# A change to a kernel

A Trainium2 kernel in raw Bass. Each change is traced through the code before it is run; then its result is given, and at the end why.

## The inputs

From the reference program:

~~~python
D_MODEL = 1024
BATCH = 1
SEQ = 512
DEPTH = 2
GRID_W = 64
CTX_LEN = 256
MLA_HEADS = 8
MLA_Q_LORA = 256
MLA_KV_LORA = 128
MLA_NOPE = 64
MLA_ROPE = 32
MLA_V = 64
ROPE_BASE = 10000.0
ATTN_QUERY_BLOCK = 128
FNET_GROUPS = 4
FNET_GROUP_DIM = 128
FNET_WIDTH = FNET_GROUPS * FNET_GROUP_DIM
NAT_HEADS = 8
NAT_HEAD_DIM = 64
NAT_WIDTH = NAT_HEADS * NAT_HEAD_DIM
NAT_WIN_H = 8
NAT_WIN_W = 16
N_BRANCHES = 3
IN_SIZES = (MLA_Q_LORA, MLA_KV_LORA, MLA_ROPE, FNET_WIDTH, NAT_WIDTH, NAT_WIDTH, NAT_WIDTH, N_BRANCHES * D_MODEL)
IN_DIM = sum(IN_SIZES)
N_GROUPS = 4
EXPERTS_PER_GROUP = 8
N_EXPERTS = N_GROUPS * EXPERTS_PER_GROUP
TOP_K = 2
D_EXPERT = 512
MOE_BLOCK = 128
LN_EPS = 1e-6
kernel_name = 'hybrid_mla_fnet_natten_hmoe_dit'
~~~

The reference program's inputs, by name, type and shape:

~~~text
x: float32 [1, 512, 1024]
c: float32 [1, 1024]
ctx: float32 [1, 256, 1024]
c_ctx: float32 [1024]
w_ada: float32 [2, 1024, 6144]
b_ada: float32 [2, 6144]
w_in: float32 [2, 1024, 5536]
b_in: float32 [2, 5536]
q_norm_g: float32 [2, 256]
kv_norm_g: float32 [2, 128]
w_uq: float32 [2, 256, 768]
w_uk: float32 [2, 128, 512]
w_uv: float32 [2, 128, 512]
rpb: float32 [2, 8, 15, 31]
w_o_mla: float32 [2, 512, 1024]
w_o_fnet: float32 [2, 512, 1024]
w_o_nat: float32 [2, 512, 1024]
w_out: float32 [2, 1024, 1024]
b_out: float32 [2, 1024]
ln1_g: float32 [2, 1024]
ln1_b: float32 [2, 1024]
w_rg: float32 [2, 1024, 4]
b_rg: float32 [2, 4]
w_re: float32 [2, 1024, 32]
b_re: float32 [2, 32]
w_gate_e: float32 [2, 32, 1024, 512]
w_up_e: float32 [2, 32, 1024, 512]
w_down_e: float32 [2, 32, 512, 1024]
ln2_g: float32 [2, 1024]
ln2_b: float32 [2, 1024]
~~~

## The kernel

This version passes the check below. Parts that the changes do not touch are left out, as marked.

~~~python
from contextlib import ExitStack
import numpy as np
import concourse.bass as bass
from concourse import mybir
F32 = mybir.dt.float32
I32 = mybir.dt.int32
F32R = mybir.dt.float32r
ALU = mybir.AluOpType
ACT = mybir.ActivationFunctionType
AX_X = mybir.AxisListType.X
P = 128
D = 1024
DEPTH = 2
SEQ, CTX = 512, 256
TOK = SEQ + CTX
NTILES = TOK // P
CTX_TILES = CTX // P
KD = D // P
GRID_W = 64
ROWS = SEQ // GRID_W
Q_LORA, KV_LORA, ROPE, NOPE, VDIM, HEADS = 256, 128, 32, 64, 64, 8
QK = NOPE + ROPE
# ... lines 23 to 28 stand in the diff
COL_G = COL_F + 4 * WIDTH
NE, EG, NG = 32, 8, 4
FE = 512
MAXB = TOK // P
NX = (2 * TOK) // (P + 1)
RAW, RING = 6, 4
# ... lines 35 to 40 left out
MLA_SCALE = float(QK ** -0.5)
# ... lines 42 to 64 stand in the diff
    c[:, C_I4:C_I4 + NG] = np.arange(NG)
# ... lines 66 to 69 left out
    c[:NE, C_TOP:C_TOP + NE] = np.arange(NE)[:, None] <= np.arange(NE)[None, :]
# ... lines 71 to 77 stand in the diff
        r = NOPE + 16 * half
        for s, sign in ((0, -1.0), (8, 1.0)):
            c[r + s:r + s + 8, C_COS + CTX:C_COS + TOK] = np.cos(a)
# ... lines 81 to 87 stand in the diff
    tok = (np.arange(NTILES)[None, :] * P + i[:, None]).astype(np.int32)
    return c, np.concatenate(dft, 1).astype(np.float32), tok, np.zeros((P, SLOTS // P), np.int32)
def program(nc, a, out):
    cst_d, dft_d, tok_d, zero_d = a["cst"], a["dft"], a["tok"], a["zeros"]
    h_d = nc.dram_tensor("h_rows", [TOK, D], F32, kind="Internal").ap()
# ... lines 93 to 100 stand in the diff
        def sem(name):
            return ctx.enter_context(nc.semaphore(name))
# ... lines 103 to 105 left out
        def ar(kb, n, off=0):
            o = int(kb * KB) + off
            return A[:, o:o + n]
        def ar3(kb, x, y):
            return ar(kb, x * y).rearrange("p (a b) -> p a b", a=x)
        cst = sb("cst", [P, C_END])
        ident = cst[:, C_ID:C_ID + P]
        ones = cst[:, C_ONE:C_ONE + P]
        tri = cst[:, C_TRI:C_TRI + P]
        x_sb = sb("x_sb", [P, NTILES, D])
# ... lines 116 to 122 left out
        bT = sb("bT", [P, 40])
# ... lines 124 to 126 left out
        mv2 = sb("mv2", [P, NTILES, 2])
# ... lines 128 to 133 stand in the diff
        gT = sb("gT", [P, 3])
# ... lines 135 to 144 left out
        hT = ar3(32, KD, TOK)
        ofT = ar3(56, 4, TOK)
        nqT, nkT, nv = ar3(68, 4, TOK), ar3(80, 4, TOK), ar3(92, NTILES, 512)
# ... lines 148 to 157 left out
        bin_rows, rpb_z, mod_rows = ar(110, P), ar(110.5, P), ar(111, P)
        zeros = ar(165, 512)
        o_mla, o_nat = ar3(125, NTILES, 512), ar3(137, NTILES, 512)
        qT = [ar(0, TOK), ar(3, TOK)]
        kT = [ar(149, TOK), ar(152, TOK)]
        ta, tb = ar(6, 512), ar(8, 512)
        PR = [ar(12, TOK), ar(15, TOK)]
        PT = [ar3(18, NTILES, P), ar3(21, NTILES, P)]
        wuq = ar3(155, 2, HEADS * QK)
        wuqp = ar3(161, 2, HEADS * QK)
# ... lines 168 to 174 stand in the diff
        ghi, glo = [rd3(16, KD, P), rd3(20, KD, P)], [rd3(24, KD, P), rd3(28, KD, P)]
        def hT_lo(k):
            return hT_los[k // 4][:, k % 4, :]
        oT_mla, oT_nat = ar3(113, 4, TOK), ar3(92, 4, TOK)
# ... lines 179 to 206 left out
        slot = [ctx.enter_context(nc.psum_tensor(f"slot{n}", [P, 1024], F32)) for n in range(2)]
# ... lines 208 to 210 left out
        vec_taken = sem("vec_taken")
        act_taken = sem("act_taken")
# ... lines 213 to 216 left out
        consts_in, x_in = sem("consts_in"), sem("x_in")
# ... lines 218 to 220 left out
        rpb_zero, rpb_in, rep_out = sem("rpb_zero"), sem("rpb_in"), sem("rep_out")
# ... lines 222 to 227 left out
        nmax_ready = sem("nmax_ready")
# ... lines 229 to 234 stand in the diff
        norm_ready = sem("norm_ready")
# ... lines 236 to 243 left out
        hT_split = [sem("hT_upper"), sem("hT_lower")]
# ... lines 245 to 262 left out
        out_done = sem("out_done")
        block = ctx.enter_context(nc.Block())
        ENG = {}
        def barrier(name, eng):
            n = ENG.get(name, 0) + 1
            ENG[name] = n
            eng.drain().then_inc(bars[name], 1)
            for other, s in bars.items():
                if other != name:
                    eng.wait_ge(s, n)
        def qtiles(L):
# ... lines 274 to 280 stand in the diff
                if i < len(items):
                    steps.append(("score", i, *items[i]))
                if 1 <= i <= len(items):
                    steps.append(("turn", i - 1, *items[i - 1]))
                if i >= 2:
                    steps.append(("value", i - 2, *items[i - 2]))
                if i % per == 1 and i // per + 1 < HEADS:
# ... lines 288 to 294 stand in the diff
            base = 2 * NTILES * L + 3 * before(L)
            return base + {"h1": 0, "cq": NTILES, "s8": 2 * NTILES, "s12": 2 * NTILES + 2 * len(qtiles(L))}[stage]
        def first_norm(n):
# ... lines 298 to 303 stand in the diff
            return (2 * NTILES + 1) * L + 1 + {"h1": 0, "cq": NTILES}[stage]
# ... lines 305 to 309 left out
        vgroups, agroups, sgroups = [], [], []
# ... lines 311 to 318 left out
        def _(pe):
            st = {"g": 0, "chunk": 0, "s": 0}
            def vec(nv_min=0):
                n = len(vgroups)
                if n >= 2:
                    pe.wait_ge(vec_taken, n - 1)
                return vbank[n % 2]
            def act():
                n = len(agroups)
                if n >= 2:
                    pe.wait_ge(act_taken, n - 1)
                return abank[n % 2]
            def close(ins, lst):
                ins.then_inc(groups_done, 1)
                st["g"] += 1
                lst.append(st["g"])
# ... lines 335 to 361 left out
            for L in range(DEPTH):
# ... lines 363 to 439 left out
                pe.wait_ge(act_taken, len(agroups))
                pe.wait_ge(mla_in, 16 * NMLA * (L + 1))
                for t in range(NTILES):
                    ps = vec()
# ... lines 444 to 458 stand in the diff
                                    ps = vec()
# ... lines 460 to 468 left out
                            heads[h] = (len(vgroups), len(agroups))
# ... lines 470 to 490 stand in the diff
                            pe.wait_ge(probs_ready, ib + i + 1)
                            pr = PR[i % 2]
# ... lines 493 to 503 left out
                        if kind == "value":
                            _, i, h, t = step
# ... lines 506 to 527 stand in the diff
# ... lines 528 to 722 left out
        def _(dve):
            st = {"v": 0, "s": 0, "c": 0}
            def link(ins):
                st["c"] += 1
                ins.then_inc(chain, 1)
                dve.wait_ge(chain, st["c"])
            def take():
                n = st["v"]
                dve.wait_ge(groups_done, vgroups[n])
                st["v"] += 1
                return vbank[n % 2]
            def take_slot(k):
                dve.wait_ge(groups_done, sgroups[st["s"]])
                st["s"] += 1
                return slot[k]
# ... lines 738 to 746 left out
            def mod_chunk(j):
                ps = take()
                cols = slice(j * 512, (j + 1) * 512)
                dve.tensor_tensor(mod_sb[0:2, cols], ps[0:2, :], mod_sb[0:2, cols], ALU.add).then_inc(vec_taken, 1)
            def mod_end(L):
                dve.wait_ge(vec_taken, st["v"])
# ... lines 753 to 760 stand in the diff
            dve.wait_ge(consts_in, 16 * NCONST)
            dve.wait_ge(sig_ready, 1)
            dve.tensor_tensor(csT[:, :, :], csT[:, :, :], crow[:, :, :], ALU.mult).then_inc(cond_ready, 1)
            mod_begin(0)
# ... lines 765 to 771 stand in the diff
                moments(x_sb[:, 0, :], 0, mv).then_inc(stats_ready, 1)
                for t in range(NTILES):
                    if t + 1 < NTILES:
                        moments(x_sb[:, t + 1, :], t + 1, mv).then_inc(stats_ready, 1)
# ... lines 776 to 815 left out
                for t in range(NTILES):
# ... lines 817 to 829 stand in the diff
                                dve.wait_ge(vec_taken, st["v"] - 1)
                                dve.tensor_tensor(ta[0:QK, 0:nn], ps[0:QK, 0:nn],
                                                  cst[0:QK, C_COS + o:C_COS + o + nn], ALU.mult
                                                  ).then_inc(vec_taken, 1)
                                ps = take()
                                link(dve.tensor_tensor(tb[0:QK, 0:nn], ps[0:QK, 0:nn],
# ... lines 836 to 862 stand in the diff
                            ps = take()
                            dve.tensor_copy(PT[i % 2][:, 0:2, :].rearrange("p a b -> p (a b)"), ps[:, 0:256]
                                            ).then_inc(vec_taken, 1)
                            dve.wait_ge(probs_ready, ib + i + 1)
                            link(dve.reciprocal(rinv[:, i % 4:i % 4 + 1], rsum[:, i % 4:i % 4 + 1]))
# ... lines 868 to 878 stand in the diff
# ... lines 879 to 1099 left out
        def _(act):
            st = {"a": 0, "i": 0}
            def take():
                n = st["a"]
                act.wait_ge(groups_done, agroups[n])
                st["a"] += 1
                return abank[n % 2]
            act.wait_ge(consts_in, 16 * NCONST)
            act.activation(csT[:, :, :], crow[:, :, :], ACT.Sigmoid).then_inc(sig_ready, 1)
            for L in range(DEPTH):
                qt, qb = qtiles(L), qblocks(L)
                barrier("act", act)
                for t in range(NTILES):
                    c = 0 if t >= CTX_TILES else 1
                    for half in range(2):
                        ps = take()
                        for q in range(4):
                            k = 4 * half + q
                            last = act.activation(hT[:, k, t * P:(t + 1) * P], ps[:, q * P:(q + 1) * P], ACT.Identity,
                                                  bias=modT[:, c, k:k + 1], scale=modT[:, c, 8 + k:9 + k])
                        last.then_inc(act_taken, 1)
                for c, (name, dst, blocks) in enumerate((("f", fT, qb), ("nq", nqT, qb), ("nk", nkT, BLOCKS))):
                    for m in range(4):
# ... lines 1123 to 1130 stand in the diff
                                ps = take()
                                act.copy(XD[:, t, half * 512:(half + 1) * 512], ps[:, :]).then_inc(act_taken, 1)
                        for g in range(GROUPS):
                            for o, nn in qb:
                                ps = take()
                                act.copy(ofT[:, g, o:o + nn], ps[:, 0:nn]).then_inc(act_taken, 1)
                act.wait_ge(mla_in, 16 * NMLA * (L + 1))
                for t in range(NTILES):
                    ps = take()
                    for k in range(3):
                        last = act.activation(cnT[:, k, t * P:(t + 1) * P], ps[:, k * P:(k + 1) * P], ACT.Copy,
# ... lines 1142 to 1186 stand in the diff
                    if u >= 2:
                        act.wait_ge(groups_done, gate_used[SLICES * L + u - 2])
                    act.copy(ghi[u % 2], graw[u % GRAW]).then_inc(ghi_ready, 1)
# ... lines 1190 to 1315 left out
        def _(pool):
            st = {"r": 0, "p": 0, "sum": 0}
            nh = cst[:, C_NH:C_NH + 2]
            def link(ins):
                st["p"] += 1
                ins.then_inc(pchain, 1)
                pool.wait_ge(pchain, st["p"])
# ... lines 1323 to 1328 left out
            def deviation_and_shift(mean_var, dst, shift):
                pool.wait_ge(stats_ready, st["r"] + 1)
                link(pool.tensor_scalar(ptmp[:, 0:1], mean_var[:, 1:2], EPS, None, ALU.add))
                link(pool.tensor_tensor(dst, ptmp[:, 0:1], nh[:, 0:1], ALU.pow))
# ... lines 1333 to 1339 stand in the diff
                nq = len(qt)
# ... lines 1341 to 1360 left out
                for s in range(2):
                    for hf in range(2):
                        o, i = NOPE + 16 * hf + 8 * s, NOPE + 16 * hf + 8 * (1 - s)
# ... lines 1364 to 1370 stand in the diff
                    for b in range(3):
                        for m in range(4):
                            for o, nn in qb:
                                if b > 0:
                                    pool.wait_ge(vec_taken, gate_vec[GS(L) + n])
# ... lines 1376 to 1411 left out
                    ).then_inc(rows_got[i % 2], 16)
# ... lines 1413 to 1419 stand in the diff
                        pool.wait_ge(X["ids"], j * 16 + 16)
# ... lines 1421 to 1443 left out
        def _(sp):
# ... lines 1445 to 1461 left out
            def mod_loads(L):
                for v_ in range(2):
                    sp.dma_start(mod_sb[v_:v_ + 1, :], a["b_ada"][L].rearrange("(o n) -> o n", o=1)
                                 ).then_inc(ada_in, 16)
# ... lines 1466 to 1473 stand in the diff
# ... lines 1474 to 1480 left out
                for v_ in range(2):
# ... lines 1482 to 1489 stand in the diff
                sp.dma_start(slot_d[n].rearrange("(p c) o -> p (c o)", p=P), zero_d).then_inc(slots_zero, 16)
            mod_rest(0)
            for L in range(DEPTH):
# ... lines 1493 to 1508 stand in the diff
                broadcast(brq[:, 384:896], b_in[L, COL_NV:COL_NV + 512]).then_inc(mla_in, 16)
# ... lines 1510 to 1521 left out
# ... lines 1522 to 1538 stand in the diff
# ... lines 1539 to 1641 left out
                sp.wait_ge(X["y"], count * 16 + 16)
# ... lines 1643 to 1646 left out
# ... lines 1647 to 1656 stand in the diff
# ... lines 1657 to 1668 left out
~~~

## The check

Each version is built for the chip and then run in the instruction-level simulator with its race detector on. The run must end, and the outputs must be finite and agree with the reference within bounds. A version can fail by a data race, a semaphore race, a deadlock, NaN or inf, wrong values, a read of memory that it has not written, or a refusal by the build. The simulator fills memory that was never written with NaN and refuses most reads of bytes that still belong to an earlier tile.

## Change 1, to the kernel above

~~~diff
--- before.py
+++ after.py
@@ -23,6 +23,9 @@
 GROUPS, GDIM = 4, 128
 WIDTH = 512
 WIN_H, WIN_W = 8, 16
+BCOL = 8
+PAIRS = HEADS // 2
+RP = 86
 IN_DIM = Q_LORA + KV_LORA + ROPE + 4 * WIDTH + 3 * D
 COL_F = Q_LORA + KV_LORA + ROPE
 COL_NQ, COL_NK, COL_NV = COL_F + WIDTH, COL_F + 2 * WIDTH, COL_F + 3 * WIDTH
@@ -42,23 +45,23 @@
 NAT_SCALE = float(64 ** -0.5)
 NEG = -1.0e30
 BLOCKS = [(CTX, SEQ), (0, CTX)]
-C_ID, C_TRI, C_ONE, C_MASK, C_CSD = 0, 128, 256, 384, 448
-C_I4, C_I32, C_EBASE, C_BLK, C_J, C_TOP = 704, 708, 740, 772, 777, 777 + NX
+C_ID, C_TRI, C_ONE, C_CSD = 0, 128, 256, 384
+C_I4, C_I32, C_EBASE, C_BLK, C_J, C_TOP = 640, 644, 676, 708, 713, 713 + NX
 C_NH = C_TOP + 64
 C_COS = C_NH + 8
 C_SIN = C_COS + TOK
 C_END = C_SIN + TOK
 NCONST = 4
+def latent_order():
+    n = np.arange(SEQ)
+    b, r, j = n // (ROWS * BCOL), n // BCOL % ROWS, n % BCOL
+    return r * GRID_W + b * BCOL + j
 def shape_constants():
     c = np.zeros((P, C_END), np.float32)
     i = np.arange(P)
     c[:, C_ID:C_ID + P] = np.eye(P)
     c[:, C_TRI:C_TRI + P] = i[:, None] < i[None, :]
     c[:, C_ONE:C_ONE + P] = 1.0
-    col = np.arange(GRID_W)
-    start = np.clip(col - WIN_W // 2, 0, GRID_W - WIN_W)
-    inside = (col[None, :] >= start[:, None]) & (col[None, :] < start[:, None] + WIN_W)
-    c[:, C_MASK:C_MASK + GRID_W] = np.tile(np.where(inside, 0.0, NEG), (2, 1))
     ang = 2 * np.pi * np.outer(i, i) / GDIM
     c[:, C_CSD:C_CSD + GDIM] = np.cos(ang) / np.sqrt(GDIM)
     c[:, C_CSD + GDIM:C_CSD + 2 * GDIM] = np.sin(ang) / np.sqrt(GDIM)
@@ -71,7 +74,7 @@
     c[:NE, C_TOP + NE:C_TOP + 2 * NE] = np.arange(NE)[:, None] < np.arange(NE)[None, :]
     c[:, C_NH:C_NH + 8] = -0.5
     c[:QK, C_COS:C_COS + TOK] = 1.0
-    t = np.arange(SEQ)
+    t = latent_order()
     inv = np.power(np.float32(10000.0), -np.arange(8, dtype=np.float32) / 8)
     for half, pos in enumerate((t // GRID_W, t % GRID_W)):
         a = inv[:, None] * pos[None, :].astype(np.float32)
@@ -81,7 +84,7 @@
             c[r + s:r + s + 8, C_SIN + CTX:C_SIN + TOK] = sign * np.sin(a)
     dft = []
     for n in (SEQ, CTX):
-        k = np.arange(n)
+        k = latent_order() if n == SEQ else np.arange(n)
         a = 2 * np.pi * (np.outer(k, k) % n) / n
         m = np.stack([np.cos(a), -np.sin(a)]) / np.sqrt(n)
         dft.append(m.reshape(2, n // P, P, n).transpose(2, 0, 1, 3).reshape(P, -1))
@@ -93,8 +96,8 @@
     y_d = nc.dram_tensor("y_slots", [SLOTS, D], F32, kind="Internal").ap()
     slot_d = [nc.dram_tensor(f"slot_tok{n}", [SLOTS, 1], I32, kind="Internal").ap() for n in range(DEPTH)]
     mod_ds = [nc.dram_tensor(f"mod_rows{n}", [96, P], F32, kind="Internal").ap() for n in range(DEPTH)]
-    RW = 2 * GRID_W - 1
-    rep_d = nc.dram_tensor("rpb_rep", [HEADS * 15, GRID_W * RW], F32, kind="Internal").ap()
+    rpb_d = nc.dram_tensor("rpb_rows", [HEADS * 15, BCOL, RP], F32, kind="Internal").ap()
+    rep_d = nc.dram_tensor("rpb_rep", [HEADS, ROWS, ROWS, BCOL * (RP - 1)], F32, kind="Internal").ap()
     with ExitStack() as ctx:
         def sb(name, shape, dt=F32):
             return ctx.enter_context(nc.sbuf_tensor(name, shape, dt))
@@ -128,6 +131,9 @@
         rstd2 = sb("rstd2", [P, NTILES])
         nmr = sb("nmr", [P, NTILES, 2])
         nmx = sb("nmx", [P, 4])
+        nat_nmx = sb("nat_nmx", [P, 8])
+        nat_sum = sb("nat_sum", [P, 8])
+        nat_inv = sb("nat_inv", [P, 8])
         mxs = sb("mxs", [P, 4])
         rsum = sb("rsum", [P, 4])
         rinv = sb("rinv", [P, 4])
@@ -168,7 +174,12 @@
         wuk, wuv = ar(137, 512), ar(139, 512)
         wkrp = ar3(134, KD, QK)
         kpa, kpb = ar(144.5, 512), ar(146.5, 512)
-        bias = [ar(104, 896), ar(107.5, 896)]
+        KBIAS = (26, 104)
+        bias = [ar3(kb, 2 * ROWS, 96) for kb in KBIAS]
+        PRn = [ar(12, 1024), ar(16, 1024)]
+        PTn = [[ar3(kb, 4, P) for kb in two] for two in ((20, 22), (24, 110))]
+        def by_rows(w):
+            return w.rearrange("p (b r j) -> p r b j", r=ROWS, j=BCOL)
         hT_hi, hT_los = rd3(32, KD, TOK), [rd3(125, KD // 2, TOK), rd3(155, KD // 2, TOK)]
         hT_tmp = [rd3(149, 1, TOK), rd3(152, 1, TOK)]
         graw = [ar3(4 * r, KD, P) for r in range(GRAW)]
@@ -229,6 +240,8 @@
         probs_ready = sem("probs_ready")
         perm_ready = sem("perm_ready")
         bias_in = [sem("bias_in0"), sem("bias_in1")]
+        rows_out, nat_fill = sem("rpb_rows_out"), sem("bias_masked")
+        nat_max, nat_probs = sem("nat_max"), sem("nat_probs")
         bias_ready = sem("bias_ready")
         mod_out, mod_back = sem("mod_out"), sem("mod_back")
         pool_sum = sem("pool_sum")
@@ -274,7 +287,18 @@
             return list(range(NTILES)) if L < DEPTH - 1 else list(range(CTX_TILES, NTILES))
         def qblocks(L):
             return BLOCKS if L < DEPTH - 1 else BLOCKS[:1]
-        def schedule(L, nat):
+        def nat_schedule(L):
+            items = [(hp, t) for hp in range(PAIRS) for t in qtiles(L)]
+            steps = []
+            for i in range(len(items) + 2):
+                if i < len(items):
+                    steps.append(("score", i, *items[i]))
+                if 1 <= i <= len(items):
+                    steps.append(("turn", i - 1, *items[i - 1]))
+                if i >= 2:
+                    steps.append(("value", i - 2, *items[i - 2]))
+            return steps
+        def schedule(L):
             items = [(h, t) for h in range(HEADS) for t in qtiles(L)]
             per, steps = len(qtiles(L)), [("head", 0)]
             for i in range(len(items) + 2):
@@ -288,7 +312,7 @@
                     steps.append(("head", i // per + 1))
             return steps
         ITEMS = [HEADS * len(qtiles(L)) for L in range(DEPTH)]
-        IB = [0, 2 * ITEMS[0]]
+        IB = [0, ITEMS[0]]
         def before(L):
             return sum(len(qtiles(k)) for k in range(L))
         def RB(L, stage):
@@ -298,6 +322,8 @@
             return 2 * n if n else 1
         def second_norm(L, n):
             return min(2 * n + 3, 2 * len(qtiles(L)))
+        def NIB(L):
+            return PAIRS * before(L)
         def NB(L):
             return 3 * before(L)
         def ZB(L, stage):
@@ -444,15 +470,21 @@
                     last = pe.matmul(ps[:, 0:512], cnT[:, 2, t * P:(t + 1) * P], wuv[:, :], start=True, stop=True)
                     close(last, vgroups)
                 barrier("pe", pe)
-                def attention(nat):
-                    ib = IB[L] + (ITEMS[L] if nat else 0)
+                def finish_heads(src, count):
+                    pe.wait_ge(vec_taken, count)
+                    for t in qt:
+                        ps = act()
+                        for k in range(4):
+                            last = pe.transpose(ps[:, k * P:(k + 1) * P], src[:, t, k * P:(k + 1) * P], ident)
+                        close(last, agroups)
+                def latent_attention():
+                    ib = IB[L]
                     heads = {}
                     turned = {}
-                    if not nat:
-                        pe.wait_ge(perm_ready, 2 * L + 2)
-                    for step in schedule(L, nat):
+                    pe.wait_ge(perm_ready, 2 * L + 2)
+                    for step in schedule(L):
                         kind = step[0]
-                        if kind == "head" and not nat:
+                        if kind == "head":
                             h = step[1]
                             for o, nn in qb:
                                 for wq in (wuq, wuqp):
@@ -470,21 +502,15 @@
                         if kind == "score":
                             _, i, h, t = step
                             nk = TOK if t >= CTX_TILES else CTX
-                            if not nat:
-                                pe.wait_ge(vec_taken, heads[h][0])
-                                pe.wait_ge(act_taken, heads[h][1])
+                            pe.wait_ge(vec_taken, heads[h][0])
+                            pe.wait_ge(act_taken, heads[h][1])
                             if ib + i >= 2:
                                 pe.wait_ge(probs_ready, ib + i - 1)
                             s = slot[(ib + i) % 2]
-                            pr = slice(64 * (h % 2), 64 * (h % 2) + 64)
                             for o, nn in ((0, min(nk, 512)), (512, nk - 512)):
                                 if nn > 0:
-                                    if nat:
-                                        last = pe.matmul(s[:, o:o + nn], nqT[pr, h // 2, t * P:(t + 1) * P],
-                                                         nkT[pr, h // 2, o:o + nn], start=True, stop=True)
-                                    else:
-                                        last = pe.matmul(s[:, o:o + nn], qT[h % 2][0:QK, t * P:(t + 1) * P],
-                                                         kT[h % 2][0:QK, o:o + nn], start=True, stop=True)
+                                    last = pe.matmul(s[:, o:o + nn], qT[h % 2][0:QK, t * P:(t + 1) * P],
+                                                     kT[h % 2][0:QK, o:o + nn], start=True, stop=True)
                             close(last, sgroups)
                         if kind == "turn":
                             _, i, h, t = step
@@ -506,22 +532,67 @@
                             pe.wait_ge(vec_taken, turned[i][0])
                             pe.wait_ge(act_taken, turned[i][1])
                             kt = NTILES if t >= CTX_TILES else CTX_TILES
-                            val = nv if nat else v
                             ps = vec()
                             for k in range(kt):
-                                last = pe.matmul(ps[:, 0:64], PT[i % 2][:, k, :], val[:, k, h * 64:(h + 1) * 64],
+                                last = pe.matmul(ps[:, 0:64], PT[i % 2][:, k, :], v[:, k, h * 64:(h + 1) * 64],
                                                  start=(k == 0), stop=(k == kt - 1))
                             close(last, vgroups)
-                    pe.wait_ge(vec_taken, len(vgroups))
-                    src = o_nat if nat else o_mla
-                    for t in qt:
-                        ps = act()
-                        for k in range(4):
-                            last = pe.transpose(ps[:, k * P:(k + 1) * P], src[:, t, k * P:(k + 1) * P], ident)
-                        close(last, agroups)
-                attention(False)
+                    finish_heads(o_mla, len(vgroups))
+                def grid_attention():
+                    nib = NIB(L)
+                    turned = {}
+                    for step in nat_schedule(L):
+                        kind, i, hp, t = step
+                        lt = t - CTX_TILES
+                        edge = lt == 3
+                        if kind == "score":
+                            if nib + i >= 2:
+                                pe.wait_ge(nat_probs, 2 * (nib + i - 1))
+                            s = slot[(nib + i) % 2]
+                            row = [slice(64 * e, 64 * e + 64) for e in range(2)]
+                            if lt < 0:
+                                parts = [(0, 0, 4)]
+                            elif edge:
+                                parts = [(0, 0, 4), (4, CTX + 384, 2), (6, CTX, 2)]
+                            else:
+                                parts = [(0, CTX + P * lt, 4), (4, 0, 4)]
+                            nb = 4 if lt < 0 else 8
+                            for to, at, blocks in parts:
+                                for e in range(2):
+                                    w = s[:, 512 * e:512 * e + 64 * nb].rearrange("p (r c) -> p r c", r=ROWS)
+                                    last = pe.matmul(w[:, :, BCOL * to:BCOL * (to + blocks)],
+                                                     nqT[row[e], hp, t * P:(t + 1) * P],
+                                                     by_rows(nkT[row[e], hp, at:at + 64 * blocks]),
+                                                     start=True, stop=True)
+                            close(last, sgroups)
+                        if kind == "turn":
+                            for e in range(2):
+                                pe.wait_ge(nat_probs, 2 * (nib + i) + e + 1)
+                                ps = act() if e else vec()
+                                for k in range(4 if lt >= 0 else 2):
+                                    o = 512 * e + k * P
+                                    last = pe.transpose(ps[:, k * P:(k + 1) * P], PRn[i % 2][:, o:o + P], ident)
+                                close(last, agroups if e else vgroups)
+                            turned[i] = (len(vgroups), len(agroups))
+                        if kind == "value":
+                            pe.wait_ge(vec_taken, turned[i][0])
+                            pe.wait_ge(act_taken, turned[i][1])
+                            if edge:
+                                tiles = [0, 1, CTX_TILES + 3, CTX_TILES]
+                            else:
+                                tiles = [t, t + 1, 0, 1] if lt >= 0 else [0, 1]
+                            ps = vec()
+                            for e in range(2):
+                                h = 2 * hp + e
+                                for k, kt in enumerate(tiles):
+                                    last = pe.matmul(ps[:, 64 * e:64 * e + 64], PTn[i % 2][e][:, k, :],
+                                                     nv[:, kt, h * 64:(h + 1) * 64],
+                                                     start=(k == 0), stop=(k == len(tiles) - 1))
+                            close(last, vgroups)
+                    finish_heads(o_nat, len(vgroups))
+                latent_attention()
                 barrier("pe", pe)
-                attention(True)
+                grid_attention()
                 pe.wait_ge(act_taken, len(agroups))
                 barrier("pe", pe)
                 n = 0
@@ -753,8 +824,8 @@
                 dve.tensor_scalar(mod_sb[0:2, D:2 * D], mod_sb[0:2, D:2 * D], 1.0, None, ALU.add)
                 dve.tensor_scalar(mod_sb[0:2, 4 * D:5 * D], mod_sb[0:2, 4 * D:5 * D], 1.0, None, ALU.add
                                   ).then_inc(z_ready, 1)
-                dve.wait_ge(rpb_in, 16 * (L + 1))
-                dve.tensor_scalar(rpb_z[0:HEADS * 15, 48:79], rpb_z[0:HEADS * 15, 48:79], 1.0 / NAT_SCALE, None,
+                dve.wait_ge(rpb_in, 32 * (L + 1))
+                dve.tensor_scalar(rpb_z[0:HEADS * 15, 0:RP], rpb_z[0:HEADS * 15, 0:RP], 1.0 / NAT_SCALE, None,
                                   ALU.mult).then_inc(bias_ready, 1)
                 ps = take()
                 dve.tensor_copy(modT[:, :, :].rearrange("p v j -> p (v j)"), ps[:, 0:32]).then_inc(vec_taken, 1)
@@ -765,7 +836,7 @@
             for j in range(12):
                 mod_chunk(j)
             mod_end(0)
-            dve.wait_ge(x_in, 32)
+            dve.wait_ge(x_in, 16 * (1 + GRID_W // BCOL))
             for L in range(DEPTH):
                 qt, qb = qtiles(L), qblocks(L)
                 barrier("dve", dve)
@@ -817,13 +888,11 @@
                     ps = take()
                     dve.tensor_copy(v[:, t, :], ps[:, 0:512]).then_inc(vec_taken, 1)
                 barrier("dve", dve)
-                def attention(nat):
-                    ib = IB[L] + (ITEMS[L] if nat else 0)
-                    scale = NAT_SCALE if nat else MLA_SCALE
-                    dst = o_nat if nat else o_mla
-                    for step in schedule(L, nat):
+                def latent_attention():
+                    ib = IB[L]
+                    for step in schedule(L):
                         kind = step[0]
-                        if kind == "head" and not nat:
+                        if kind == "head":
                             h = step[1]
                             for o, nn in qb:
                                 ps = take()
@@ -836,27 +905,13 @@
                                                   cst[0:QK, C_SIN + o:C_SIN + o + nn], ALU.mult))
                                 dve.tensor_tensor(qT[h % 2][0:QK, o:o + nn], ta[0:QK, 0:nn], tb[0:QK, 0:nn],
                                                   ALU.add).then_inc(vec_taken, 1)
-                        if kind == "head" and nat:
-                            h = step[1]
-                            dve.wait_ge(hT_split[0], KD * L + h + 1)
-                            dve.tensor_tensor(hT_lo(h), hT[:, h, :], hT_tmp[h % 2][:, 0, :].bitcast(F32),
-                                              ALU.subtract).then_inc(hT_split[1], 1)
-                            dve.wait_ge(bias_in[h % 2], 32 * (L * HEADS // 2 + h // 2 + 1))
-                            bv = bias[h % 2].rearrange("p (m c) -> p m c", c=GRID_W)
-                            link(dve.tensor_tensor(
-                                bv, bv, cst[:, C_MASK:C_MASK + GRID_W].unsqueeze(1).to_broadcast([P, 14, GRID_W]),
-                                ALU.add))
                         if kind == "score":
                             _, i, h, t = step
                             nk = TOK if t >= CTX_TILES else CTX
                             s = take_slot((ib + i) % 2)
-                            if nat and t >= CTX_TILES:
-                                o = (6 - 2 * (t - CTX_TILES)) * GRID_W
-                                link(dve.tensor_tensor(s[:, CTX:TOK], s[:, CTX:TOK], bias[h % 2][:, o:o + SEQ],
-                                                       ALU.add))
                             k = i % 4
                             link(dve.tensor_reduce(mxs[:, k:k + 1], s[:, 0:nk], AX_X, ALU.max))
-                            dve.tensor_scalar(nmx[:, k:k + 1], mxs[:, k:k + 1], -scale, None, ALU.mult
+                            dve.tensor_scalar(nmx[:, k:k + 1], mxs[:, k:k + 1], -MLA_SCALE, None, ALU.mult
                                               ).then_inc(nmax_ready, 1)
                         if kind == "turn":
                             _, i, h, t = step
@@ -868,11 +923,49 @@
                         if kind == "value":
                             _, i, h, t = step
                             ps = take()
-                            dve.tensor_scalar(dst[:, t, h * 64:(h + 1) * 64], ps[:, 0:64],
+                            dve.tensor_scalar(o_mla[:, t, h * 64:(h + 1) * 64], ps[:, 0:64],
                                               rinv[:, i % 4:i % 4 + 1], None, ALU.mult).then_inc(vec_taken, 1)
-                attention(False)
+                def split_lower(c):
+                    dve.wait_ge(hT_split[0], KD * L + c + 1)
+                    dve.tensor_tensor(hT_lo(c), hT[:, c, :], hT_tmp[c % 2][:, 0, :].bitcast(F32),
+                                      ALU.subtract).then_inc(hT_split[1], 1)
+                def grid_attention():
+                    nib = NIB(L)
+                    for step in nat_schedule(L):
+                        kind, i, hp, t = step
+                        lt = t - CTX_TILES
+                        if kind == "score":
+                            if i % len(qt) == 0:
+                                dve.wait_ge(bias_in[hp % 2], 128 * (PAIRS // 2 * L + hp // 2 + 1))
+                            s = take_slot((nib + i) % 2)
+                            for e in range(2):
+                                k = 2 * (i % 4) + e
+                                n = 8 if lt >= 0 else 4
+                                w = s[:, 512 * e:512 * e + 64 * n].rearrange("p (r c) -> p r c", r=ROWS)
+                                o = 0 if 0 <= lt < 3 else 32
+                                add = bias[hp % 2][:, ROWS * e:ROWS * e + ROWS, o:o + BCOL * n]
+                                dve.tensor_tensor_reduce(w, w, add, -NAT_SCALE, -NEG, ALU.add, ALU.min,
+                                                         nat_nmx[:, k:k + 1]).then_inc(nat_max, 1)
+                            if i % len(qt) in (1, 3):
+                                split_lower(2 * hp + i % len(qt) // 2)
+                        if kind == "turn":
+                            ps = take()
+                            n = 4 if lt >= 0 else 2
+                            dve.tensor_copy(PTn[i % 2][0][:, 0:n, :].rearrange("p a b -> p (a b)"), ps[:, 0:n * P]
+                                            ).then_inc(vec_taken, 1)
+                            dve.wait_ge(nat_probs, 2 * (nib + i) + 2)
+                            k = 2 * (i % 4)
+                            link(dve.reciprocal(nat_inv[:, k:k + 2], nat_sum[:, k:k + 2]))
+                        if kind == "value":
+                            ps = take()
+                            for e in range(2):
+                                h, k = 2 * hp + e, 2 * (i % 4) + e
+                                last = dve.tensor_scalar(o_nat[:, t, h * 64:(h + 1) * 64], ps[:, 64 * e:64 * e + 64],
+                                                         nat_inv[:, k:k + 1], None, ALU.mult)
+                            last.then_inc(vec_taken, 1)
+                latent_attention()
                 barrier("dve", dve)
-                attention(True)
+                grid_attention()
                 barrier("dve", dve)
                 def gate_lower(u):
                     dve.wait_ge(ghi_ready, SLICES * L + u + 1)
@@ -1123,8 +1216,13 @@
                         for o, nn in blocks:
                             ps = take()
                             col = 4 * c + m
-                            act.activation(dst[:, m, o:o + nn], ps[:, 0:nn], ACT.Identity,
-                                           bias=bT[:, col:col + 1], scale=1.0).then_inc(act_taken, 1)
+                            parts = [(o, 0, nn)]
+                            if name == "nq" and o == CTX:
+                                parts = [(CTX, 64, SEQ - 64), (TOK - 64, 0, 64)]
+                            for to, at, count in parts:
+                                last = act.activation(dst[:, m, to:to + count], ps[:, at:at + count], ACT.Identity,
+                                                      bias=bT[:, col:col + 1], scale=1.0)
+                            last.then_inc(act_taken, 1)
                     if name == "f":
                         for t in qt:
                             for half in range(2):
@@ -1142,45 +1240,79 @@
                                               scale=gT[:, k:k + 1])
                     last.then_inc(act_taken, 1)
                 barrier("act", act)
-                def attention(nat):
-                    ib = IB[L] + (ITEMS[L] if nat else 0)
-                    scale = NAT_SCALE if nat else MLA_SCALE
-                    for step in schedule(L, nat):
+                def latent_attention():
+                    ib = IB[L]
+                    for step in schedule(L):
                         kind = step[0]
-                        if kind == "head" and not nat:
+                        if kind == "head":
                             h = step[1]
                             for o, nn in BLOCKS:
                                 ps = take()
                                 act.copy(kT[h % 2][0:NOPE, o:o + nn], ps[0:NOPE, 0:nn]).then_inc(act_taken, 1)
-                        if kind == "head" and nat:
-                            h = step[1]
-                            act.copy(hT_tmp[h % 2][:, 0, :], hT[:, h, :]).then_inc(hT_split[0], 1)
-                            if h >= 1:
-                                act.wait_ge(hT_split[1], KD * L + h)
-                                act.copy(hT_hi[:, h - 1, :], hT[:, h - 1, :])
                         if kind == "score":
                             _, i, h, t = step
                             nk = TOK if t >= CTX_TILES else CTX
                             act.wait_ge(nmax_ready, ib + i + 1)
                             k = i % 4
                             act.activation(PR[i % 2][:, 0:nk], slot[(ib + i) % 2][:, 0:nk], ACT.Exp,
-                                           bias=nmx[:, k:k + 1], scale=scale, accum_out=rsum[:, k:k + 1]
+                                           bias=nmx[:, k:k + 1], scale=MLA_SCALE, accum_out=rsum[:, k:k + 1]
                                            ).then_inc(probs_ready, 1)
                         if kind == "turn" and step[3] >= CTX_TILES:
                             i = step[1]
                             ps = take()
                             act.copy(PT[i % 2][:, 2:6, :].rearrange("p a b -> p (a b)"), ps[:, :]
                                      ).then_inc(act_taken, 1)
-                    dst = oT_nat if nat else oT_mla
                     for t in qt:
                         ps = take()
-                        act.copy(dst[:, :, t * P:(t + 1) * P], ps[:, :].rearrange("p (a b) -> p a b", a=4)
+                        act.copy(oT_mla[:, :, t * P:(t + 1) * P], ps[:, :].rearrange("p (a b) -> p a b", a=4)
                                  ).then_inc(act_taken, 1)
-                attention(False)
+                def split_first(c):
+                    act.copy(hT_tmp[c % 2][:, 0, :], hT[:, c, :]).then_inc(hT_split[0], 1)
+                def split_upper(c):
+                    act.wait_ge(hT_split[1], KD * L + c + 1)
+                    act.copy(hT_hi[:, c, :], hT[:, c, :])
+                def grid_attention():
+                    nib = NIB(L)
+                    for step in nat_schedule(L):
+                        kind, i, hp, t = step
+                        lt = t - CTX_TILES
+                        if kind == "score":
+                            nk = 512 if lt >= 0 else CTX
+                            for e in range(2):
+                                act.wait_ge(nat_max, 2 * (nib + i) + e + 1)
+                                k = 2 * (i % 4) + e
+                                act.activation(by_rows(PRn[i % 2][:, 512 * e:512 * e + nk]),
+                                               slot[(nib + i) % 2][:, 512 * e:512 * e + nk].rearrange(
+                                                   "p (r b j) -> p r b j", r=ROWS, j=BCOL), ACT.Exp,
+                                               bias=nat_nmx[:, k:k + 1], scale=-1.0, accum_out=nat_sum[:, k:k + 1]
+                                               ).then_inc(nat_probs, 1)
+                            c = i % len(qt)
+                            if c in (0, 2):
+                                split_first(2 * hp + c // 2)
+                            elif c == 1 and hp:
+                                split_upper(2 * hp - 1)
+                            elif c == 3:
+                                split_upper(2 * hp)
+                        if kind == "turn":
+                            n = 4 if lt >= 0 else 2
+                            ps = take()
+                            act.copy(PTn[i % 2][1][:, 0:n, :].rearrange("p a b -> p (a b)"), ps[:, 0:n * P]
+                                     ).then_inc(act_taken, 1)
+                    for t in qt:
+                        lt = t - CTX_TILES
+                        ps = take()
+                        w = ps[:, :].rearrange("p (a b) -> p a b", a=4)
+                        if lt == 3:
+                            for hf, o in ((0, TOK - 64), (1, CTX)):
+                                last = act.copy(oT_nat[:, :, o:o + 64], w[:, :, 64 * hf:64 * hf + 64])
+                        else:
+                            o = t * P if lt < 0 else t * P + 64
+                            last = act.copy(oT_nat[:, :, o:o + P], w)
+                        last.then_inc(act_taken, 1)
+                latent_attention()
                 barrier("act", act)
-                attention(True)
-                act.wait_ge(hT_split[1], KD * (L + 1))
-                act.copy(hT_hi[:, KD - 1, :], hT[:, KD - 1, :])
+                grid_attention()
+                split_upper(KD - 1)
                 barrier("act", act)
                 def gate_upper(u):
                     act.wait_ge(graw_in[u % GRAW], 16 * ((SLICES * L + u) // GRAW + 1))
@@ -1333,7 +1465,7 @@
                 pool.tensor_scalar(shift, mean_var[:, 0:1], dst, -1.0, ALU.mult, ALU.mult).then_inc(rstd_ready, 1)
                 st["r"] += 1
             pool.memset(zeros, 0.0).then_inc(yz_ready, 1)
-            pool.memset(rpb_z, 0.0).then_inc(rpb_zero, 1)
+            pool.memset(rpb_z, NEG).then_inc(rpb_zero, 1)
             pool.wait_ge(consts_in, 16 * NCONST)
             for L in range(DEPTH):
                 qt, qb = qtiles(L), qblocks(L)
@@ -1364,7 +1496,12 @@
                         last = pool.tensor_copy(b_[:, :, o:o + 8], a_[:, :, i:i + 8])
                 last.then_inc(perm_ready, 1)
                 barrier("pool", pool)
-                barrier("pool", pool)
+                for b in range(2):
+                    if b == 1:
+                        barrier("pool", pool)
+                    w = bias[b]
+                    pool.memset(w[:, :, 32:64], 0.0)
+                    pool.memset(w[:, :, 64:96], NEG).then_inc(nat_fill, 1)
                 barrier("pool", pool)
                 n = 0
                 for jc in range(2):
@@ -1413,7 +1550,7 @@
                 barrier("pool", pool)
                 X = extra[L]
                 if L + 1 < DEPTH:
-                    pool.memset(rpb_z, 0.0).then_inc(rpb_zero, 1)
+                    pool.memset(rpb_z, NEG).then_inc(rpb_zero, 1)
                 count = pool.value_load(ctl[0:1, NX:NX + 1], min_val=0, max_val=NX)
                 with pool.Fori(0, NX) as j:
                     with pool.If(j < count):
@@ -1466,8 +1603,10 @@
                 sp.dma_start(bin_rows[0:40, :], b_in[L, COL_F:IN_DIM].rearrange("(j p) -> j p", p=P)
                              ).then_inc(ada_in, 16)
                 sp.wait_ge(rpb_zero, L + 1)
-                sp.dma_start(rpb_z[0:HEADS * 15, 48:79], a["rpb"][L].rearrange("h r c -> (h r) c")
-                             ).then_inc(rpb_in, 16)
+                with nc.allow_non_contiguous_dma("two copies of the position table"):
+                    table = a["rpb"][L].rearrange("h r c -> (h r) c")
+                    sp.dma_start(rpb_z[0:HEADS * 15, 15:31], table[:, 7:23]).then_inc(rpb_in, 16)
+                    sp.dma_start(rpb_z[0:HEADS * 15, 47:78], table).then_inc(rpb_in, 16)
                 for j in range(2):
                     load_chunk(a["w_ada"][L, :, j * 512:(j + 1) * 512])
             def mod_rest(L):
@@ -1482,8 +1621,11 @@
                     sp.dma_start(mod_rows[16 * v_:16 * v_ + 16, :], mod_ds[L][48 * v_:48 * v_ + 16, :]
                                  ).then_inc(mod_back, 16)
             mod_loads(0)
-            sp.dma_start(x_sb[:, CTX_TILES:NTILES, :], a["x"].rearrange("b (t p) d -> p (b t) d", p=P)
-                         ).then_inc(x_in, 16)
+            def grid_block(ap, b):
+                return ap[0].rearrange("(r b j) d -> b r j d", r=ROWS, j=BCOL)[b]
+            for b in range(GRID_W // BCOL):
+                sp.dma_start(x_sb[64 * (b % 2):64 * (b % 2) + 64, CTX_TILES + b // 2, :], grid_block(a["x"], b)
+                             ).then_inc(x_in, 16)
             sp.dma_start(x_sb[:, 0:CTX_TILES, :], a["ctx"].rearrange("b (t p) d -> p (b t) d", p=P)
                          ).then_inc(x_in, 16)
             for n in range(DEPTH):
@@ -1493,16 +1635,20 @@
                 barrier("sp", sp)
                 sp.dma_start(dft, dft_d).then_inc(dft_in, 16)
                 sp.wait_ge(bias_ready, L + 1)
-                sp.dma_start(rep_d.rearrange("r (c w) -> r c w", w=RW),
-                             rpb_z[0:HEADS * 15, 0:RW].unsqueeze(1).to_broadcast([HEADS * 15, GRID_W, RW])
-                             ).then_inc(rep_out, 16)
+                sp.dma_start(rpb_d, rpb_z[0:HEADS * 15, 0:RP].unsqueeze(1).to_broadcast([HEADS * 15, BCOL, RP])
+                             ).then_inc(rows_out, 16)
+                sp.wait_ge(rows_out, 16 * (L + 1))
+                for r in range(ROWS):
+                    sp.dma_start(rep_d[:, :, r, :], bass.AP(
+                        rpb_d.tensor, (7 - r) * BCOL * RP,
+                        [[15 * BCOL * RP, HEADS], [BCOL * RP, ROWS], [1, BCOL * (RP - 1)]])).then_inc(rep_out, 16)
                 if L == 0:
                     sp.wait_ge(yz_ready, 1)
                     for half in range(2):
                         sp.dma_start(y_d[XBASE:SLOTS, half * 512:(half + 1) * 512].rearrange("(b p) d -> p b d", p=P),
                                      zeros.unsqueeze(1).to_broadcast([P, NX, 512])).then_inc(y_zero, 16)
                 load_chunk(w_in[L, :, COL_NK:COL_NK + 512])
-                sp.wait_ge(rep_out, 16 * (L + 1))
+                sp.wait_ge(rep_out, 16 * ROWS * (L + 1))
                 sp.wait_ge(y_zero, 32)
                 sp.wait_ge(groups_done, mark["dft_done", L])
                 broadcast(brq[:, 0:384], b_in[L, 0:384]).then_inc(mla_in, 16)
@@ -1522,17 +1668,26 @@
                 load_chunk(w_in[L, :, 0:416])
                 load_chunk(w_in[L, :, COL_NV:COL_NV + 512])
                 barrier("sp", sp)
+                per = len(qtiles(L))
+                def load_bias(hp):
+                    for e in range(2):
+                        w = bias[hp % 2][:, ROWS * e:ROWS * e + ROWS, :]
+                        at = (2 * hp + e) * ROWS * ROWS * BCOL * (RP - 1)
+                        for hf in range(2):
+                            for q, o, n, x in ((0, 0, 32, 15 - 8 * hf), (1, 64 + 16 * hf, 16, 54 + 8 * hf)):
+                                sp.dma_start(w[64 * hf:64 * hf + 64, :, o:o + n], bass.AP(
+                                    rep_d.tensor, at + x,
+                                    [[RP - 1, ROWS * BCOL], [ROWS * BCOL * (RP - 1), ROWS], [1, n]])
+                                ).then_inc(bias_in[hp % 2], 16)
+                sp.wait_ge(nat_fill, 2 * L + 1)
+                load_bias(0)
                 barrier("sp", sp)
-                per = len(qtiles(L))
-                with nc.allow_non_contiguous_dma("diagonals of the position bias"):
-                    for h in range(HEADS):
-                        if h >= 2:
-                            sp.wait_ge(nmax_ready, IB[L] + ITEMS[L] + per * (h - 1))
-                        for rr in range(2):
-                            src = bass.AP(rep_d.tensor, (h * 15 + 1 - rr) * GRID_W * RW + 63,
-                                          [[RW - 1, GRID_W], [GRID_W * RW, 14], [1, GRID_W]])
-                            sp.dma_start(bias[h % 2][rr * 64:(rr + 1) * 64, :].rearrange("p (m c) -> p m c", c=GRID_W),
-                                         src).then_inc(bias_in[h % 2], 16)
+                for hp in range(1, PAIRS):
+                    if hp == 1:
+                        sp.wait_ge(nat_fill, 2 * L + 2)
+                    else:
+                        sp.wait_ge(nat_max, 2 * (NIB(L) + per * (hp - 1)))
+                    load_bias(hp)
                 def load_slice(u):
                     n, m = u // 4, u % 4
                     col = COL_G + (n % 3) * D + (n // 3) * 512 + m * P
@@ -1647,10 +1802,11 @@
                 else:
                     for n, t in enumerate(qtiles(L)):
                         sp.wait_ge(x_ready, before(L) + n + 1)
-                        sp.dma_start(out[0, (t - CTX_TILES) * P:(t - CTX_TILES + 1) * P, :], x_sb[:, t, :]
-                                     ).then_inc(out_done, 16)
+                        for hf in range(2):
+                            sp.dma_start(grid_block(out, 2 * (t - CTX_TILES) + hf), x_sb[64 * hf:64 * hf + 64, t, :]
+                                         ).then_inc(out_done, 16)
                     barrier("sp", sp)
-            sp.wait_ge(out_done, 16 * (NTILES - CTX_TILES))
+            sp.wait_ge(out_done, 32 * (NTILES - CTX_TILES))
 _NAMES = ["x", "c", "ctx", "c_ctx", "w_ada", "b_ada", "w_in", "b_in", "q_norm_g", "kv_norm_g", "w_uq", "w_uk", "w_uv",
           "rpb", "w_o_mla", "w_o_fnet", "w_o_nat", "w_out", "b_out", "ln1_g", "ln1_b", "w_rg", "b_rg", "w_re", "b_re",
           "w_gate_e", "w_up_e", "w_down_e", "ln2_g", "ln2_b"]
~~~

### Trace

1. Hunks in order.
- Constants: BCOL=8, PAIRS=4, RP=86. C_MASK goes and the later columns move down 64. `latent_order` permutes the rotary and DFT tables.
- DRAM: `rpb_d` is new and `rep_d` becomes [8,8,8,680]. SBUF: `nat_nmx/sum/inv` [128,8].
- Arena: `bias` at 26 and 104, `PRn` at 12 and 16, `PTn` at 20, 22, 24 and 110.
- Semaphores: `rows_out`, `nat_fill`, `nat_max`, `nat_probs`. IB becomes [0,48] and NIB is new.
- PE, DVE and ACT: grid attention over head pairs, with scores in `slot`. `nq` is stored rotated by 64 columns.
- Pool: NEG fill of `rpb_z`, and bias fills.
- SP: two table copies, the `rep_d` build, `load_bias`, and x/out by column blocks.

2. Constants. C_CSD 384 plus 256 is 640; I4 640, I32 644, EBASE 676, BLK 708 and J 713 keep their old widths. Position n is block n//64, row n//8%8, column n%8. `grid_block` splits r*64+b*8+j the same way, so x, rotary, DFT and out agree. `np.outer(k, k)` permutes both DFT sides.

3. x and out. There are eight x loads plus one context load, and the wait is `16 * (1 + GRID_W // BCOL)` = 144. Block 7 lands in partitions 64-127 of tile 5. Out writes two DMAs per tile over four tiles, and 32*4 = 128 matches the last wait. The source is [8,8,1024] and the destination [64,1024]: element counts agree, but whether the builder accepts unequal shapes is not printed. The score matmul raises the same question, [8,32] output against [8,4,8] moving.

4. Do the diagonals index the right bias? `rpb_z` holds d=-8..7 at 15..30 and d=-15..15 at 47..77, NEG elsewhere. The source for row r starts at `(7 - r) * BCOL * RP`, so key row k gets table row k-r+7. A partition step of 85 across copies of width 86 reads index x-j+c.
- Half 0 of tile 0 is query block 1, keys from block 0: d=c-8-j, x=15, index 15+(d+8). Half 1: d=c-16-j, x=7, the same index.
- Edge half 0 is block 7 with keys 6 and 7: x=54, index 62+d. Half 1 is block 0: x=62, index 62+d.

The last position in a run is 62+595+15=672, under 680; the least index is 7-7=0. The clipped starts 0 and 48 occur only in blocks 0 and 7, which use the unmasked copy.

5. Table DMAs. `rpb_in` receives 32 per layer and the wait is 32*(L+1). The memset reaches `rpb_zero` before the loads. DVE's scaling raises `bias_ready`, then `rpb_d` is written, and `sp.wait_ge(rows_out, 16 * (L + 1))` stands before the rep reads. Eight rep DMAs give 128 per layer, awaited as `16 * ROWS * (L + 1)`. NEG scaled by 8 is -8e30, still finite.

6. Bias buffers: 16*96 floats are 6 KiB, so 26..32 and 104..110. Bias 0 is filled during the first attention, where printed buffers end at `PT` 24 and restart at `hT` 32; some aliases are left out. `nv` ends at 104. `PTn` at 110..112 covers `bin_rows`, `rpb_z` and `mod_rows`, whose printed readers finish before the attention barriers. Pool still makes three barriers there.

Does `nat_fill` on the second memset cover the first? The Trainium skill's GPSIMD page says each core starts the next instruction after finishing its share of the last, and completion needs all eight cores. So the count covers both, and both memsets give each core the same partitions.

7. Bias counts: eight DMAs are 128, and DVE waits 128 for hp 0, 256 for hp 2, 384 for layer 1's first. SP reloads for hp=2 after `2 * (NIB(L) + per * (hp - 1))` = 12 in layer 0, exactly all twelve reductions of pair 0. DVE had already seen pair 0's full 128, so increments do not mix.

8. Scores. Could e=0 and e=1, on different row tiles, hit one bank? Their outputs start at 512*e, which is the next bank. A second start in one bank clears bits only, and the parts use disjoint columns with no accumulation. Context fills 256 columns, other tiles 512, so DVE reads only written words. Item 2 waits `nat_probs` 2, which is item 0; middle item 12 waits 22, items 0 to 10; layer 1's first, NIB=24, waits 46. DVE on bank e=1 meets ACT on e=0, different banks.

9. Softmax. DVE stores -(s+b)/8 and its minimum; ACT with scale -1.0 plus that minimum gives x minus max. The seed 1e30 is no smaller than any masked value, and unmasked keys exist. In0 is PSUM and in1 SBUF, so there is one PSUM input. That the two scalars are scale and seed, in that order, is inferred from the call; the definition is not printed.

Tile 0 takes bias 0:64, keys then zeros; the edge takes 32:96, zeros, blocks 6-7, blocks 0-1; context takes 32:64. These match `parts`. The `by_rows` write restores block-row order, so `tiles` [t,t+1,0,1] and [0,1,5,2] match the transposes.

10. Reuse. PE issues turn i-2 before score i, so the DVE result for item i, which ACT awaits, implies `PRn[i%2]` is free. Value i-2 precedes turn i, so `PTn` is free. `nat_nmx` has four items' space while the slots hold two. `link` follows the reciprocal before value reads it. Each vgroup gets one `vec_taken`: turn e=0 and value. Each e=1 turn gets one `act_taken`.

11. hT split. ACT first-copies chunks 2hp and 2hp+1 at indices 0 and 2; DVE subtracts at 1 and 3. Before chunk 2 overwrites `hT_tmp[0]`, `split_upper(2 * hp)` at index 3 has waited for the subtraction of chunk 0. Before chunk 3, index 1 waited for chunk 1. DVE's wait at index 1 needs ACT's index 0 only, so there is no cycle. Chunk 7 closes with `split_upper(KD - 1)`, in layer 1 too with four items per pair.

12. Query rotation: `nqT` columns 256..703 are blocks 1-7, 704..767 block 0. Output copies put tile lt at t*128+64, and the edge halves at 704 and 256, which undoes it. `oT_nat` overwrites `nv` only after `pe.wait_ge(vec_taken, count)`, by which time every value product is done.

13. Weighing. No fault is established. The open points are builder acceptance of unequal shapes, the reduce's argument meaning and unseen aliases at 26..32. The riskiest new access is the diagonal bias load, closed by `[RP - 1, ROWS * BCOL]` giving x-j+c inside one table row. The forecast is a pass, with refusal by the build the main alternative.

Verdict before the run: it passes the check (chance of passing: 75 in 100).

### Result

The version passed the check. It also gave the right result on a Trainium2 chip.

## Why change 1 passed

A near version failed with a data race:

~~~text
RaceCondition: Serialization hazard (Pool instruction with Q7 core 4 writing SBUF partitions 64-79 then Pool instruction with Q7 core 0 writing SBUF partitions 64-79): the earlier instruction is Pool instruction #36 and engine Pool is only synchronized with Pool instructions through #35 when the current instruction issues; two Q7 cores both reading, or both writing, the same 16 SBUF partitions at the same time can corrupt data and hang the Pool engine (seen on trn2 hardware). Make the Pool engine wait for the earlier instruction's completion before it issues the current one.
Earlier instruction:
[cut]
~~~

From that version to this one:

~~~diff
--- before.py
+++ after.py
@@ -932,5 +932,4 @@
                 def grid_attention():
                     nib = NIB(L)
-                    dve.wait_ge(nat_fill, 2 * L + 2)
                     for step in nat_schedule(L):
                         kind, i, hp, t = step
@@ -1503,6 +1502,5 @@
                     w = bias[b]
                     pool.memset(w[:, :, 32:64], 0.0)
-                    pool.memset(w[0:64, :, 80:96], NEG)
-                    pool.memset(w[64:P, :, 64:80], NEG).then_inc(nat_fill, 1)
+                    pool.memset(w[:, :, 64:96], NEG).then_inc(nat_fill, 1)
                 barrier("pool", pool)
                 n = 0
@@ -1682,8 +1680,11 @@
                                     [[RP - 1, ROWS * BCOL], [ROWS * BCOL * (RP - 1), ROWS], [1, n]])
                                 ).then_inc(bias_in[hp % 2], 16)
+                sp.wait_ge(nat_fill, 2 * L + 1)
                 load_bias(0)
                 barrier("sp", sp)
                 for hp in range(1, PAIRS):
-                    if hp >= 2:
+                    if hp == 1:
+                        sp.wait_ge(nat_fill, 2 * L + 2)
+                    else:
                         sp.wait_ge(nat_max, 2 * (NIB(L) + per * (hp - 1)))
                     load_bias(hp)
~~~

The place where it could most easily have broken is the Pool fill of `bias`. In the near version `pool.memset(w[:, :, 32:64], 0.0)` starts at partition 0, so core 4 writes partitions 64-79. Two instructions later `pool.memset(w[64:P, :, 64:80], NEG)` starts at partition 64, so core 0 writes those same partitions, with no wait between. The message gives this rule and names cores 4 and 0. That #36 is the first of those memsets is likely: `w[0:64, :, 80:96]` reaches no partition above 63.

Now `pool.memset(w[:, :, 64:96], NEG)` starts at partition 0 over all 128 partitions, as its neighbour does. Every core keeps its own sixteen partitions, and no core shares them with another.

The wider fill also covers columns that `load_bias` writes at `64 + 16 * hf`. So SP now waits `nat_fill` at `2 * L + 1` before `load_bias(0)` and at `2 * L + 2` before pair 1. The dropped DVE wait is replaced through `bias_in`, which rises only after SP's wait. The Trainium skill's GPSIMD page says a core goes on after finishing its share and that completion needs all eight cores, so the count on the second memset also covers the zeros.

The trace in hindsight. Step 6 decided it: both memsets "give each core the same partitions", which is what the near version lacked. Recounts agree: eight bias DMAs give 128, pair 0 has 6 items times 2 = 12 `nat_max` increments, and the last diagonal read is 62+595+15 = 672. Step 6 left unsaid that the NEG fill overlaps the loaded columns, which the `nat_fill` waits order.

Step 9 inferred the reduce's argument order, step 3 left unequal shapes open, and step 6 rested on left-out aliases at 26..32. The right result settles the first two; for the aliases it shows no conflict in this kernel.

To carry over. When Pool memsets without a wait between them write one buffer, compare their start partitions: cores are counted from each operand's start, so a memset from partition 0 that reaches past partition 63 and one from partition 64 put two cores on the same sixteen partitions.
